# A change to a kernel

A Trainium2 kernel in Tile. Each change is traced through the code before it is run; then its result is given, and at the end why.

## The inputs

From the reference program:

~~~python
D_MODEL = 1024
BATCH = 1
SEQ = 512
DEPTH = 2
DEC_BATCH = 1
DEC_SEQ = 64
PAST_LEN = 512
CHUNK = 64
N_A_LAYERS = DEPTH // 2
N_B_LAYERS = DEPTH - N_A_LAYERS
CONV_WIDTH = 31
CONV_STATE = CONV_WIDTH - 1
N_HEADS = 16
HEAD_DIM = D_MODEL // N_HEADS
N_KV_HEADS = 4
GROUP = N_HEADS // N_KV_HEADS
D_FF = -(-8 * D_MODEL // (3 * 256)) * 256
Q_BLOCK = 128
EPS = 1e-6
kernel_name = "yoco_conformer_conv_stick_breaking_stream_step"
_drawn_inputs = setup_inputs
def setup_inputs(seed: int = 0) -> dict:
    key = jax.random.key(seed)
    ks = jax.random.split(key, 24)
    f32 = jnp.float32
    D, HD, KVD = D_MODEL, N_HEADS * HEAD_DIM, N_KV_HEADS * HEAD_DIM
    def nrm(k, shape, scale):
        return jax.random.normal(k, shape, f32) * scale
    def gain(k, shape):
        return 1.0 + 0.05 * jax.random.normal(k, shape, f32)
    return {
        "x_prompt": nrm(ks[0], (BATCH, SEQ, D), 1.0),
        "x_sample": nrm(ks[1], (DEC_BATCH, DEC_SEQ, D), 1.0),
        "state_conv": nrm(ks[2], (N_A_LAYERS, DEC_BATCH, CONV_STATE, D), 0.5),
        "cache_k": nrm(ks[3], (DEC_BATCH, PAST_LEN, N_KV_HEADS, HEAD_DIM), 1.0),
        "cache_v": nrm(ks[4], (DEC_BATCH, PAST_LEN, N_KV_HEADS, HEAD_DIM), 1.0),
        "a_norm_g": gain(ks[5], (N_A_LAYERS, D)),
        "conv_w_in": nrm(ks[6], (N_A_LAYERS, D, 2 * D), D ** -0.5),
        "conv_b_in": nrm(ks[7], (N_A_LAYERS, 2 * D), 0.02),
        "conv_w_dw": nrm(ks[8], (N_A_LAYERS, CONV_WIDTH, D), CONV_WIDTH ** -0.5),
        "conv_b_dw": nrm(ks[9], (N_A_LAYERS, D), 0.02),
        "conv_ln_g": gain(ks[10], (N_A_LAYERS, D)),
        "conv_ln_b": nrm(ks[11], (N_A_LAYERS, D), 0.02),
        "conv_w_out": nrm(ks[12], (N_A_LAYERS, D, D), D ** -0.5),
        "conv_b_out": nrm(ks[13], (N_A_LAYERS, D), 0.02),
        "kv_norm_g": gain(ks[14], (D,)),
        "w_kv": nrm(ks[15], (D, 2 * KVD), D ** -0.5),
        "b_norm_g": gain(ks[16], (N_B_LAYERS, D)),
        "w_q": nrm(ks[17], (N_B_LAYERS, D, HD), D ** -0.5),
        "w_o": nrm(ks[18], (N_B_LAYERS, HD, D), HD ** -0.5),
        "ffn_norm_g": gain(ks[19], (DEPTH, D)),
        "ffn_w_gu": nrm(ks[20], (DEPTH, D, 2 * D_FF), D ** -0.5),
        "ffn_w_down": nrm(ks[21], (DEPTH, D_FF, D), D_FF ** -0.5),
        "final_norm_g": gain(ks[22], (D,)),
    }
def setup_inputs(seed=0):
    import zlib
    import numpy as np
    out = dict(_drawn_inputs(seed))
    spreads = {}
    factors = {'conv_ln_b': 4.063, 'b_norm_g': 5.208}
    for name, (base, spread) in spreads.items():
        noise = np.random.default_rng([zlib.crc32(name.encode()), seed]).standard_normal(out[name].shape)
        drawn = base * np.exp(spread * noise) if base else spread * noise
        out[name] = __import__('jax').numpy.asarray(drawn.astype(out[name].dtype))
    for name, factor in factors.items():
        out[name] = (out[name] * factor).astype(out[name].dtype)
    return out
~~~

## The kernel

This version passes the check below. Parts that the changes do not touch are left out, as marked.

~~~python
import concourse.bass as bass
from concourse import mybir
F32 = mybir.dt.float32
F32R = mybir.dt.float32r
BF16 = mybir.dt.bfloat16
AF = mybir.ActivationFunctionType
ALU = mybir.AluOpType
E = mybir.EngineType
P = 128
D = 1024
NC = D // P
SEQ = 512
DEC = 64
T = SEQ + DEC
HA = T // 2
W = 31
# ... lines 17 to 24 left out
YW = UW - CS
# ... lines 26 to 33 left out
N_PE = (4, 6, 6, 8, 13, 12, 15, 16)
# ... lines 35 to 57 left out
ORDER = (0, 4, 1, 5, 2, 6, 3, 7)
DK = ((0, 6), (6, 14), (14, 22))
PAIRS = ((0, 4), (1, 5), (2, 6), (3, 7))
# ... lines 61 to 64 left out
FIRST = ((("b0", "b1"), ("b4", "b5")), (("b4", "b5"), ("b0", "b1")))
FIRST_ALONE = (("b2", "b3", "b0"), ("b2", "b3", "b4"))
# ... lines 67 to 74 left out
class Plan:
# ... lines 76 to 82 left out
        self.port = 0.0
    def op(self, eng, cost, fn, reads=(), writes=(), lat=0.0, group=None, bias=0.0, urgent=False, port=False):
        i, deps = len(self.ops), set()
        for k in reads:
            if k in self.w:
                deps.add(self.w[k])
            self.r.setdefault(k, []).append(i)
        for k in writes:
            deps.update(self.r.pop(k, ()))
            if k in self.w:
                deps.add(self.w[k])
            self.w[k] = i
        deps.discard(i)
        self.ops.append((eng, cost, fn, deps, lat, group, bias, urgent, port or eng == "Pool"))
        self.end.append(0.0)
    def edge(self, d, i):
        a, b = self.ops[d], self.ops[i]
        return a[4] + (self.SAME.get(a[0], 0.0) if a[0] == b[0] else max(0.2 if a[0] == "PE" else 0.0, self.TO.get(b[0], 0.2)))
    def order(self):
# ... lines 102 to 104 left out
        for i in range(n0, n):
# ... lines 106 to 108 left out
            for d in new:
                succ[d].append(i)
# ... lines 111 to 121 left out
        for i in range(n0, n):
            if not left[i]:
                ready.setdefault(self.ops[i][0], []).append(i)
        for _ in range(n - n0):
            best = None
            for e, lst in ready.items():
                if lst:
                    t = max(self.free.get(e, 0.0), min(avail[i] for i in lst))
# ... lines 130 to 146 left out
            for j in succ[i]:
                avail[j] = max(avail[j], self.end[i] + self.edge(i, j))
                left[j] -= 1
                if not left[j]:
                    ready.setdefault(self.ops[j][0], []).append(j)
# ... lines 152 to 158 left out
def build(tc, xT, vec, st, ck, cv, w_in, w_out, gu, down, wk, wv, wq, wo, yT, csp, css, kp, ks, vp, vs):
    nc = tc.nc
    from contextlib import ExitStack
    ctx = ExitStack()
    base = ctx.enter_context(tc.tile_pool(name="base", bufs=1))
    wpool = ctx.enter_context(tc.tile_pool(name="wpool", bufs=1))
    xpool = ctx.enter_context(tc.tile_pool(name="xpool", bufs=1))
    kpool = ctx.enter_context(tc.tile_pool(name="kpool", bufs=1))
    psum = []
    def psum_pool(name):
        if psum:
            psum.pop().close()
        psum.append(ExitStack())
        return psum[0].enter_context(tc.tile_pool(name=name, bufs=1, space=bass.MemoryType.PSUM, reuse_waits="tile"))
    pp = psum_pool("pp0")
    srcs, units, tile_units, jobs = [], [], {}, []
    def src(ap, n):
        srcs.append((ap, n))
        return len(srcs) - 1
    def direct(ap, n):
        i = src(ap, n)
        tile_units[i] = []
        for a in range(0, n, 512):
            tile_units[i].append(len(units))
            units.append(("raw", i, a, min(n - a, 512)))
    def fast(pairs, k, order=FAST):
        w, first = k * P, len(jobs)
        lo = [src(p[0], 2 * w) for p in pairs]
        up = [src(p[1], 2 * w) for p in pairs]
        jobs.extend((i0, i1, k, {}) for i0, i1 in zip(lo, up))
        for m in order:
            for j in range(first, len(jobs)):
                i0, i1, _, us = jobs[j]
                us[m] = len(units)
                units.append({1: ("raw", i0, 0, w), 2: ("raw", i0, w, w), 4: ("raw", i1, w, w)}.get(m, ("sum", j, m, w)))
    def ffn_srcs(l):
        direct(gu[l, 0], 1024)
        direct(gu[l, NF], 1024)
# ... lines 197 to 203 stand in the diff
                if last:
                    for m in PAIRS[3]:
                        direct(down[l, m][:, a * P : b * P], (b - a) * P)
    ends = []
    for c in range(NC):
        for o in (NC, 0):
            direct(w_in[c + o], 1024)
    ends.append((len(srcs), len(units)))
    for m in ORDER:
        direct(w_out[m], 1024)
    ffn_srcs(0)
    ends.append((len(srcs), len(units)))
    for t in range(2):
        direct(wk[t], 1024)
    for t in range(2):
        direct(wv[t], 1024)
    for m in range(NC):
        direct(wq[m], 1024)
    for m in range(NC):
        direct(wo[0, m], 512)
    ends.append((len(srcs), len(units)))
    for m in ORDER:
        direct(wo[1, m], 512)
    ffn_srcs(1)
    ends.append((len(srcs), len(units)))
    h_all = base.tile([P, NC, T], F32, name="h")
    h = [h_all[:, c, :] for c in range(NC)]
    X = {}
    def load_raw(i, tag):
        ap, n = srcs[i]
        X[("raw", i)] = t = wide(tag).tile([P, 1024], F32, name=f"wr{i}", tag=tag)
        nc.sync.dma_start(t[:, :n], ap)
    def wide(tag):
        return wpool if tag in WPOOL else cur[0]
    vecs = base.tile([P, NV], F32, name="vecs")
    nc.sync.dma_start(vecs[:, :V_DW], vec[:, :V_DW])
    first = wpool.tile([P, 1024], F32, name="wr0", tag="wr0")
# ... lines 241 to 265 left out
        X[key] = (pool or cur[0]).tile(list(shape), dt, name="_".join(map(str, key)), tag=tag)
        return X[key]
    cur = [base]
    def act(n, scaled=True):
        return 0.186 + n * 0.000834 if scaled else 0.16 + n * 0.000715
    def dve(n, ptr=False):
        return n / 960 + (0.13 if ptr else 0.07)
# ... lines 273 to 278 left out
    def newps(key, tag):
        if isinstance(tag, tuple):
            def f():
                X[key] = [tile(key + (q,), t, (P, 512), pool=pp) for q, t in enumerate(tag)]
            op("PE", 0.0, f, writes=list(tag))
        else:
            op("PE", 0.0, lambda: tile(key, tag, (P, 1024), pool=pp), writes=both(tag))
    def table(name, reads=()):
# ... lines 287 to 293 left out
    for u, (kind, i, _, _) in enumerate(units):
# ... lines 295 to 301 left out
    def advance():
# ... lines 303 to 311 left out
        while pos["unit"] < len(units):
# ... lines 313 to 322 left out
            for q in list(raw_at):
                if last_use[q] == u:
                    free["wr"].append(raw_at.pop(q))
# ... lines 326 to 328 left out
    def sum_op(j, m, tag, x, y, sub=True):
        n = jobs[j][2] * P
        def f(e):
            t = tile(("S", j, m), tag, (P, 512))
            eng(e).tensor_tensor(t[:, :n], x[1](), y[1](), op=ALU.subtract if sub else ALU.add)
# ... lines 334 to 352 left out
    def sum_after(j, m):
        i0, _, k, _ = jobs[j]
        n = k * P
        if m == 6:
            t = X[("St", j, 6)]
            def f(e):
                X[("S", j, 3)] = v = X[("S", j, 6)]
                eng(e).tensor_tensor(v[:, :n], X[("raw", i0)][:, n : 2 * n], v[:, :n], op=ALU.subtract)
            op(S_ENG[3], cst(S_ENG[3], n), lambda: f(S_ENG[3]), reads=[raw_at[i0]], writes=[t], port=True)
        else:
            free["S"].append(X[("St", j, m)])
    def split_unit(u, tag):
# ... lines 365 to 367 left out
        if kind == "sum":
# ... lines 369 to 371 left out
            def get():
                return X[("S", i, a)][:, :n]
        else:
            st = (raw_at[i], int(a > 0))
            le = lo_eng[0]
            def get():
# ... lines 378 to 383 left out
        def hi():
            if not bank:
                place()
            nc.scalar.activation(X[("w", u)][0][:, :n], get(), AF.Copy)
        def hi_bank():
            place()
            t = tile(("hp", u), bank, (P, 512), F32R, pool=pp)
            nc.scalar.activation(t[:, :n], get(), AF.Copy)
        def lo():
            a, b = X[("hp", u) if bank else ("w", u)], X[("w", u)][1]
            a = a if bank else a[0]
            eng(le).tensor_tensor(b[:, :n], get(), a.bitcast(F32)[:, :n], op=ALU.subtract)
        if bank:
            le = "DVE"
            op("ACT", act(n, False), hi_bank, reads=[st], writes=[bank, th, tl])
            op("ACT", act(n, False), hi, reads=[st], writes=[th])
            op(le, cst(le, n), lo, reads=[st, bank], writes=[tl])
        else:
            op("ACT", act(n, False), hi, reads=[st], writes=[th, tl])
            op(le, cst(le, n), lo, reads=[st, th], writes=[tl], port=True)
# ... lines 404 to 407 left out
    def drop(*us):
        for u in us:
            free["w"].append(unit_at[u])
        advance()
    def take():
        while pos["tile"] not in tile_units:
            pos["tile"] += 1
        pos["tile"] += 1
        return pos["tile"] - 1
# ... lines 417 to 421 left out
    def by_part(tag):
        return [(tag, 0), (tag, 1)]
# ... lines 424 to 429 left out
    def by_half(x):
        return [tuple(t[:, a : a + w] for t in x) for (a, w) in HALVES]
# ... lines 432 to 437 left out
    def mm_ops(dst, tag, wi, xkeys, start=True, stop=True, halves=(0, 1), xdeps=None, order=None, keep=False):
        n = len(xkeys)
        for q, k in enumerate(order or range(n)):
            xk, u = xkeys[k], tile_units[wi][k // 4]
            def f(k=k, xk=xk, u=u, q=q):
                hi, lo = X[("w", u)]
                o = full(X[dst])
                s = slice(k % 4 * P, (k % 4 + 1) * P)
                for j in range(3):
                    for hf in halves:
                        v = X[xk][hf]
                        xh, xl = v() if callable(v) else v
                        nc.tensor.matmul(
                            o[hf], (hi, hi, lo)[j][:, s], (xh, xl, xh)[j],
                            start=(start and q == 0 and j == 0), stop=(stop and q == n - 1 and j == 2),
                        )
            deps = xdeps(xk) if xdeps else [xk + ("h",), xk + ("l",)]
            if isinstance(tag, tuple):
                out = [tag[hf] for hf in halves]
            else:
                out = [tag] if len(halves) == 2 else [(tag, halves[0])]
            op("PE", 3 * len(halves) * pe(HA), f, reads=wkeys(u) + deps, writes=out, group=None if wi < 2 * NC else (wi, halves))
        if not keep:
            drop(*tile_units[wi])
# ... lines 462 to 526 left out
    def sums_op(key, tag, parts, halves=(0, 1), segs=None, bias=99.0):
        for j, (t, dep) in enumerate(parts):
            def f(j=j, t=t):
                for hf in halves:
                    o = full(X[key])[hf]
                    for i, (q, a, n) in enumerate(segs[hf] if segs else ((0,) + HALVES[hf],)):
# ... lines 533 to 537 left out
    def split_x(c, g):
        def hi():
            a, b = (xpool.tile([P, T], F32R, name=f"x{p}{c}_{g}", tag=f"x{p}{c}") for p in "hl")
            X[("xt", c)] = (a, b)
            X[("x", c)] = by_half((a, b))
            nc.scalar.activation(a, h[c], AF.Copy, scale=col(g + c))
        def lo():
            a, b = X[("xt", c)]
            nc.vector.scalar_tensor_tensor(b, h[c], col(g + c), a.bitcast(F32), op0=ALU.mult, op1=ALU.subtract)
        op("ACT", act(T), hi, reads=H(c) + ["vecs"], writes=[("x", c, "h")] + by_part(f"xh{c}") + by_part(f"xl{c}"))
        op("DVE", dve(T, True), lo, reads=H(c) + [("x", c, "h")], writes=[("x", c, "l")], port=True)
    xkeys = [("x", c) for c in range(NC)]
    def add_h(m, key, tag, bias=None):
        def f():
            for p, (a, n) in zip(full(X[key]), HALVES):
                hs = h[m][:, a : a + n]
                if bias is None:
                    nc.vector.tensor_tensor(hs, p, hs, op=ALU.add)
                else:
                    nc.vector.scalar_tensor_tensor(hs, p, col(bias), hs, op0=ALU.add, op1=ALU.add)
        op("DVE", dve(T, bias is not None) + 0.07, f, reads=tags(tag), writes=H(m))
    conv_pool = ExitStack()
    cp = conv_pool.enter_context(tc.tile_pool(name="conv", bufs=1, reuse_waits="tile"))
# ... lines 561 to 565 left out
    prs = [0]
# ... lines 567 to 570 left out
    def warm(n):
        newps(("warm",), "p2")
# ... lines 573 to 579 left out
    for c in range(NC):
        sqx.append(cp.tile([P, YW], F32, name=f"sqx{c}", tag=f"y{c}")[:, :T])
# ... lines 582 to 590 left out
    wi = take()
    newps(("pg", 0), "p0")
    mm_ops(("pg", 0), "p0", wi, xkeys)
    newps(("cs",), "p3")
# ... lines 595 to 597 left out
        op(e, cst(e, T), f, reads=[("y", b)], writes=[("y", a)], port=True)
# ... lines 599 to 602 left out
    op("ACT", 0.36, lambda: nc.scalar.activation(dw2[:, :, 0], vecs[:, V_DW:NV], AF.Copy), reads=["vecdw"], writes=["dwh"])
    op("DVE", 0.33, lambda: nc.vector.tensor_tensor(dw2[:, :, 1], vecs[:, V_DW:NV], dwf[:, :, 0], op=ALU.subtract), reads=["dwh"], writes=["dwl"], port=True)
    def taps(c):
        ts = [t for t in range(W) if t % 2 or t // 2 >= N_PE[c]]
        return ts[: len(ts) - N_POOL[c]], ts[len(ts) - N_POOL[c] :]
# ... lines 608 to 638 left out
    def conv(c):
# ... lines 640 to 643 left out
        def hi():
            nc.scalar.activation(tile(("uh", c), "uh", (P, UW), F32R), X[("u", c)], AF.Copy)
        def lo():
            nc.vector.tensor_tensor(tile(("ul", c), "ul", (P, UW), F32R), X[("u", c)], X[("uh", c)].bitcast(F32), op=ALU.subtract)
        op("ACT", act(UW, False), hi, reads=[ut], writes=["uh"])
        op("DVE", dve(UW), lo, reads=[ut, "uh"], writes=["ul"], port=True)
        n = N_PE[c]
        for i in range(n):
            k = c * W + 2 * i
            def f(i=i, k=k):
                d = tile(("dg", c, i), f"dg{i}", (P, 2, P), F32R)
                for j in range(2):
                    nc.scalar.activation(d[:, j, :], ident, AF.Copy, scale=dwf[:, k, j : j + 1])
# ... lines 657 to 665 left out
        newps(("py", c), yt)
        for i in range(n):
            def f(i=i):
                d, uh, ul = X[("dg", c, i)], X[("uh", c)], X[("ul", c)]
                for j, (a, b) in enumerate(((0, uh), (0, ul), (1, uh))):
# ... lines 671 to 676 left out
        for i, t in enumerate(dts):
# ... lines 678 to 685 left out
        for i, t in enumerate(pts):
            m = prs[0] % N_PR
            prs[0] += bool(i)
            def f(i=i, t=t, m=m):
# ... lines 690 to 692 left out
                else:
                    nc.scalar.activation(tile(("pr", c, i), f"pr{m}", (P, YW)), src, AF.Copy, scale=wt)
# ... lines 695 to 709 left out
        op("DVE", dve(YW), lambda: nc.vector.tensor_tensor(X[dst], X[dst], X[src], op=ALU.add), reads=[sk], writes=[dk], port=True)
# ... lines 711 to 716 left out
            op("DVE", dve(YW), lambda: nc.vector.tensor_tensor(tile(("ys",), "ys", (P, YW)), X[("y", 0)], X[("y", 1)], op=ALU.add), reads=[("y", 0), ("y", 1)], writes=["ys"], port=True)
# ... lines 718 to 729 left out
    for c in range(NC):
        if c:
            wi = take()
            newps(("pg", c), "p0")
            mm_ops(("pg", c), "p0", wi, xkeys)
        gate(c)
        wi = take()
        newps(("pa", c), "p1")
        mm_ops(("pa", c), "p1", wi, xkeys)
        glu(c)
        if c == K_AT:
            newps(("pk",), "p0")
# ... lines 742 to 745 left out
            op("ACT", act(YW, False), lambda: nc.scalar.activation(tile(("kneg",), "kneg", (P, YW)), X[("pk",)][:, YO : YO + YW], AF.Copy), reads=["p0"], writes=["kneg"])
            op("DVE", dve(YW, True), lambda: nc.vector.scalar_tensor_tensor(X[("ys",)], X[("kneg",)], 4.0, X[("ys",)], op0=ALU.mult, op1=ALU.add), reads=["kneg"], writes=["ys"], port=True)
# ... lines 748 to 751 left out
    newps(("cl",), "p0")
    newps(("cl2",), "p1")
# ... lines 754 to 762 left out
    def g():
        nc.vector.scalar_tensor_tensor(var(), X[("cl2",)][:, O0 : O0 + T], 1.0 / D, var(), op0=ALU.mult, op1=ALU.subtract)
    op("ACT", act(T), f, reads=["p0"], writes=["ta"], urgent=True)
    op("DVE", dve(T, True), g, reads=["p1"], writes=["ta"], urgent=True)
    op("DVE", 0.08 + T / 1920, lambda: nc.vector.tensor_scalar(var(), var(), 0.0, EPS, op0=ALU.max, op1=ALU.add), writes=["ta"], urgent=True, port=True)
# ... lines 768 to 771 left out
    def f():
        nc.scalar.activation(tile(("nm",), "nm", (P, T)), X[("cl",)][:, O0 : O0 + T], AF.Copy, scale=-1.0 / D)
    if ZF_POOL:
        op("ACT", act(T, False), f, reads=["p0"], writes=["nm"])
    for c in range(NC):
        zt = f"pr{prs[0] % N_PR}"
        prs[0] += 1
# ... lines 779 to 796 left out
        def hi(c=c):
            a, b = (xpool.tile([P, T], F32R, name=f"z{p}{c}", tag=f"x{p}{c}") for p in "hl")
            X[("z", c)] = by_half((a, b))
            X[("zt", c)] = (a, b)
            nc.scalar.activation(a, X[("zf", c)][:, :T], AF.Copy)
        def lo(c=c):
            a, b = X[("zt", c)]
            nc.vector.tensor_tensor(b, X[("zf", c)][:, :T], a.bitcast(F32), op=ALU.subtract)
# ... lines 805 to 813 left out
        op("ACT", act(T, False), hi, reads=[zt], writes=[("x", c, "h"), ("x", c, "l"), ("z", c, "h")], urgent=c == 0)
        op("DVE", dve(T), lo, reads=[zt, ("z", c, "h")], writes=[("z", c, "l")], urgent=c == 0, port=True)
# ... lines 816 to 822 left out
    def single(order="fx"):
        for q in order:
            if spots[q]:
                return spots[q].pop(0)
        raise AssertionError("no place")
    def give(tag):
        spots[tag[0]].append(tag)
    def spot_tile(key, tag, dt=F32):
        return tile(key, tag, (P, T), dt, pool=xpool if tag[0] == "x" else None)
    def operands(res, gk, srcs_, engs, order, last=False, plain=False):
        lo_h, up_h = slice(0, HA), slice(HA, T)
        res.extend({} for _ in srcs_)
        def pair(c, name, get, reads, prods, two):
# ... lines 836 to 838 left out
            else:
                tags = [single(order) for _ in range(1 + two)]
            hk, lk = ([(tags[0], 0)], [(tags[0], 1)]) if len(tags) == 1 else map(by_part, tags)
            def hi():
                if not two:
                    t = spot_tile(k, tags[0], F32R)
                    X[k] = (t[:, lo_h], t[:, up_h])
                elif len(tags) == 1:
                    t = tile(k, tags[0], (P, 2, T), F32R, pool=kpool)
                    X[k] = (t[:, 0, :], t[:, 1, :])
                else:
                    X[k] = tuple(spot_tile(k + (q,), t, F32R) for q, t in enumerate(tags))
                nc.scalar.activation(X[k][0], get(), AF.Copy)
            def lo():
                a, b = X[k]
                nc.vector.tensor_tensor(b, get(), a.bitcast(F32), op=ALU.subtract)
            n = T if two else HA
            op("ACT", act(n, False), hi, reads=reads, writes=hk + lk)
            op("DVE", dve(n), lo, reads=reads + hk, writes=lk, port=True)
            use = [len(prods)]
            for q, p in enumerate(prods):
                sl = slice(q * HA, q * HA + HA)
                res[c][p] = ((lambda k=k, sl=sl: tuple(t[:, sl] if two else t for t in X[k])), hk + lk, use, tags)
        def sums(c):
            lo_src, up_src, (l0, l1), (u0, u1), _ = srcs_[c]
            ta, tb = single(order), single(order)
            ka, kb = (gk, c, "ta"), (gk, c, "tb")
            def t1(e):
                spot_tile(ka, ta)
                e.tensor_tensor(X[ka][:, lo_h], lo_src()[:, up_h], lo_src()[:, lo_h], op=ALU.subtract)
            def t7(e):
                e.tensor_tensor(X[ka][:, up_h], up_src()[:, up_h], lo_src()[:, up_h], op=ALU.subtract)
            def t6(e):
                spot_tile(kb, tb)
                e.tensor_tensor(X[kb][:, lo_h], up_src()[:, up_h], X[ka][:, lo_h], op=ALU.subtract)
            def t4(e):
                e.tensor_tensor(X[kb][:, up_h], up_src()[:, lo_h], X[kb][:, lo_h], op=ALU.subtract)
            lst = (
                (t1, [l0, l1], by_part(ta)), (t7, [l1, u1], [(ta, 1)]),
                (t6, [u1, (ta, 0)], by_part(tb)), (t4, [u0, (tb, 0)], [(tb, 1)]),
# ... lines 879 to 881 left out
            pair(c, "b57", lambda: X[ka], by_part(ta), (5, 7), True)
            give(ta)
            pair(c, "b64", lambda: X[kb], by_part(tb), (6, 4), True)
            give(tb)
        for c, (lo_src, up_src, (l0, l1), uk, _) in enumerate(srcs_):
            yield 1 + 3 * plain
            if plain:
                pair(c, "b2", up_src, uk, (2, 3), True)
                pair(c, "b12", lambda lo_src=lo_src: lo_src()[:, up_h], [l1], ("12",), False)
            pair(c, "b1", lambda lo_src=lo_src: lo_src()[:, lo_h], [l0], (1,), False)
        for c in range(len(srcs_)):
            yield 6
            sums(c)
        for c, (lo_src, up_src, (_, l1), uk, done) in enumerate(srcs_):
            yield 2 + last
            if not plain:
                pair(c, "b2", up_src, uk, (2, 3), True)
            if last:
                pair(c, "b12", lambda lo_src=lo_src: lo_src()[:, up_h], [l1], ("12",), False)
            for t in done:
                give(t)
    todo_ = []
    def prepare_operands(reserve=0, force=False):
        while todo_:
            gen, need = todo_[0]
            if need and not force and len(spots["x"]) + len(spots["f"]) - reserve < need:
                break
            need = next(gen, None)
            if need is None:
                todo_.pop(0)
            else:
                todo_[0] = (gen, need)
    def product(j, m, ops_, bank, start):
        u = jobs[j][3][m]
        for q, o in enumerate(ops_):
            get, deps, use, tags = o[m]
            def f(q=q, get=get):
                hi, lo = X[("w", u)]
                xh, xl = get()
                out = X[("j", j, bank)][:, :HA]
                s = slice(q * P, q * P + P)
                for i, (a, b) in enumerate(((hi, xh), (hi, xl), (lo, xh))):
# ... lines 924 to 928 left out
    def used(ops_, m):
        for o in ops_:
            _, _, use, tags = o[m]
            use[0] -= 1
            if not use[0]:
                for t in tags:
                    give(t)
    jn = [0]
    def run_jobs(ops_, evacs, last, banks=("b0", "b1", "b2", "b3", "b4", "b5"), order=FAST):
        js = range(jn[0], jn[0] + len(evacs))
        jn[0] += len(evacs)
        for q, j in enumerate(js):
            for i, bank in enumerate("ABC"):
                X[("jb", j, bank)] = tag = banks[3 * q + i]
                op("PE", 0.0, lambda j=j, bank=bank, tag=tag: tile(("j", j, bank), tag, (P, 512), pool=pp), writes=[tag])
        for m in order:
# ... lines 945 to 948 left out
            if last:
                used(ops_, m)
                prepare_operands()
    def ffn(l, mixer, g_next, nrm_next, x_busy, k_busy):
# ... lines 953 to 955 left out
        free["wr"].append("wr3")
# ... lines 957 to 963 left out
        r0t = single()
        xt, xops = {}, []
        def scale():
            newps(cs, ("b6", "b7"))
            sums_op(cs, ("b6", "b7"), [(lambda: nrm.ss(0), "ss0")])
            def f():
                r0 = spot_tile(("r0", l), r0t)
# ... lines 971 to 975 left out
            op("ACT", act(T) + 0.19, f, reads=["b6", "b7", "tbl"], writes=by_part(r0t))
            op("ACT", act(T), g, reads=["tbl"], writes=by_part(r0t))
        def rest():
# ... lines 979 to 992 left out
            op("DVE", dve(T), g, reads=by_part(r0t), writes=["sq1"], port=True)
            op("DVE", dve(T), g, reads=by_part(r0t), writes=["sq1"], port=True)
# ... lines 995 to 997 left out
            give(r0t)
        def scaled(m):
            xt[m] = single()
            def f():
                nc.vector.scalar_tensor_tensor(spot_tile(("xs", l, m), xt[m]), h[m], col(V_FG + l * NC + m), X[("r0", l)], op0=ALU.mult, op1=ALU.mult)
            op("DVE", dve(T, True), f, reads=H(m) + by_part(r0t), writes=by_part(xt[m]), port=True)
        def x_operands(c):
            res = []
            todo_.append((operands(res, ("x", l, c), [
                ((lambda: X[("xs", l, c)]), (lambda: X[("xs", l, c + 4)]), by_part(xt[c]), by_part(xt[c + 4]), (xt[c], xt[c + 4]))
            ], TX_ENG, "fx", plain=True), 0))
            prepare_operands(force=True)
            xops.extend(res)
        if l:
            for i, m in enumerate(ORDER[:4]):
                nrm.add_to(0, not i, m)
            scale()
        for i, m in enumerate(ORDER):
# ... lines 1016 to 1021 left out
            if l or i > 2:
                for q in ORDER[:4] if i == 3 and not l else (m,):
# ... lines 1024 to 1027 left out
        hbanks.extend(("b6", "b7"))
# ... lines 1029 to 1031 left out
        at = []
        def gate_up(m, evacs):
            tg, tu = single("xf"), single("xf")
            kg, ku = ("t1", l, m), ("a", l, m)
            lo, up = slice(0, HA), slice(HA, T)
            at.append(tu)
            def copy(k, tag, sl, get, bank, first):
                part = int(sl.start > 0)
                def f():
                    t = spot_tile(k, tag) if first else X[k]
                    nc.scalar.activation(t[:, sl], get(), AF.Copy)
                op("ACT", act(HA, False), f, reads=[bank], writes=by_part(tag) if first else [(tag, part)])
            def add(k, tag, sl, get, bank):
                part = int(sl.start > 0)
                op("DVE", dve(HA), lambda: nc.vector.tensor_tensor(X[k][:, sl], get(), X[k][:, sl], op=ALU.add), reads=[bank], writes=[(tag, part)])
            def evac(p, get, bank):
                if p in ("t0", "t1", "a0", "a1"):
                    copy(*((kg, tg) if p[0] == "t" else (ku, tu)), (lo, up)[int(p[1])], get, bank, p[1] == "0")
                elif p == 1:
                    copy(kg, tg, lo, get, bank, True)
                elif p == 7:
                    copy(ku, tu, up, get, bank, True)
                elif p == 6:
                    copy(ku, tu, lo, get, bank, False)
                elif p == 2:
                    add(kg, tg, lo, get, bank)
                elif p == 5:
                    add(ku, tu, up, get, bank)
                elif p == 4:
                    add(ku, tu, lo, get, bank)
                else:
                    copy(kg, tg, up, get, bank, False)
            evacs.append(evac)
            def scale_by(k):
                nc.gpsimd.tensor_tensor(X[k], X[k], r, op=ALU.mult)
            def finish():
                op("Pool", pool(T), lambda: scale_by(kg), reads=["r"], writes=by_part(tg))
                op("ACT", act(T, False), lambda: nc.scalar.activation(X[kg], X[kg], AF.Silu), reads=["tbl"], writes=by_part(tg))
                op("Pool", pool(T), lambda: scale_by(ku), reads=["r"], writes=by_part(tu))
                op("DVE", dve(T), lambda: nc.vector.tensor_tensor(X[ku], X[ku], X[kg], op=ALU.mult), reads=by_part(tg), writes=by_part(tu), port=True)
# ... lines 1072 to 1077 stand in the diff
            def val(m):
                return lambda: X[("a", l, m)]
            ts = [(val(m), val(m + n), by_part(at[m]), by_part(at[m + n]), (at[m], at[m + n])) for m in range(a, a + n)]
            todo_.append((operands(aops[g], ("a", l, g), ts, T_ENG, ("xf", "xf", "fx")[g], l == 1 and g == 2), 0))
        def plain(m, tags_):
            for q, o in enumerate(xops):
                X[("px", l, q)] = [o[1][0], o["12"][0]]
                X[("px", l, q + 4)] = [o[2][0], o[3][0]]
            def deps(xk):
                o = xops[xk[2] % 4]
                return o[1][1] + o["12"][1] if xk[2] < 4 else o[2][1]
            evacs = []
            finish = gate_up(m, evacs)
            for q, tag in enumerate(tags_):
                wi = take()
                newps(("pg", l, q), tag)
                mm_ops(("pg", l, q), tag, wi, [("px", l, c) for c in range(NC)], xdeps=deps, order=ORDER)
            for q, tag in enumerate(tags_):
                for hf in range(2):
                    evacs[0](("t", "a")[q] + str(hf), lambda q=q, hf=hf: full(X[("pg", l, q)])[hf], tag[hf])
            used(xops, "12")
            return finish
        plain(0, FIRST[l])()
        evacs = []
        finish = gate_up(1, evacs)
        run_jobs(xops, evacs, False, FIRST_ALONE[l], ALONE)
        finish()
        for m in range(2, NF, 2):
# ... lines 1106 to 1112 stand in the diff
                f()
        prepare_operands(force=True)
        table("natural_log_exp_and_others")
        def down_evac(pair):
            a, b = pair
            def evac(p, get, bank):
                m, hf = {1: (a, 0), 7: (b, 1), 6: (b, 0), 2: (a, 0), 5: (b, 1), 4: (b, 0), 3: (a, 1)}[p]
                sl = slice(hf * HA, hf * HA + HA)
                op("DVE", dve(HA), lambda: nc.vector.tensor_tensor(h[m][:, sl], get(), h[m][:, sl], op=ALU.add), reads=[bank], writes=[("h", m, hf)])
            return evac
        def finished(m):
            nrm_next.add(m, "DVE" if l == 1 and m in FIN_DVE else "Pool")
            if l == 1:
                out_gain(m)
# ... lines 1127 to 1133 stand in the diff
                run_jobs(aops[g], [down_evac(p) for p in prs], prs == PAIRS[2:])
                if g == 2 and len(prs) == 2:
                    for p in prs:
                        for m in p:
                            finished(m)
            prepare_operands(force=True)
        if g_next is not None:
            for m in ORDER:
                split_x(m, g_next)
        else:
            tail(l, aops[2], nrm_next, finished)
        flush()
        section()
        pool_.close()
    hg = {}
    def out_gain(m):
        if m in Y_POOL:
            hg[m] = single("xf")
            def f():
                nc.scalar.activation(spot_tile(("hg", m), hg[m]), h[m], AF.Copy, scale=col(V_FIN + m))
            op("ACT", act(T), f, reads=H(m), writes=by_part(hg[m]))
    def tail(l, ops_, nrm, finished):
        n = len(ops_)
        for q, o in enumerate(ops_):
            X[("ax", q)] = [o[1][0], o["12"][0]]
            X[("ax", n + q)] = [o[2][0], o[3][0]]
        axk = [("ax", q) for q in range(2 * n)]
        def deps(xk):
            o = ops_[xk[1] % n]
            return o[1][1] + o["12"][1] if xk[1] < n else o[2][1]
        for q in PAIRS[2]:
            finished(q)
        m, m2 = PAIRS[3]
        tag = {m: ("b3", "b4"), m2: ("b0", "b1")}
        wi = {q: take() for q in (m, m2)}
        for q in (m, m2):
            newps(("pd", q), tag[q])
        op("ACT", 0.0, lambda: nrm.ss(1), writes=both("ss1"))
        op("ACT", 0.0, lambda: tile(("sqc",), "sq1", (P, 5 * P), pool=base), writes=["sq1"])
        for hf, (a, n_) in enumerate(HALVES):
            sl = slice(a, a + n_)
            for q in (m, m2):
                mm_ops(("pd", q), tag[q], wi[q], axk, halves=(hf,), xdeps=deps, keep=not hf)
                def f(q=q, hf=hf, sl=sl):
                    nc.vector.tensor_tensor(h[q][:, sl], full(X[("pd", q)])[hf], h[q][:, sl], op=ALU.add)
# ... lines 1179 to 1187 left out
            for q in range(NC // 2):
                yk, yt = ("yo", q, hf), single("xf")
                def mk(yk=yk, yt=yt):
                    X[yk] = spot_tile(yk, yt).rearrange("p (c t) -> p c t", c=2)
                op("DVE", 0.0, mk, writes=by_part(yt))
                for c in (2 * q, 2 * q + 1):
# ... lines 1194 to 1199 left out
                    if c in Y_POOL:
                        op("Pool", pool(n_), f, reads=by_part(hg[c]) + [("r", hf)], writes=[(yt, c % 2)])
# ... lines 1202 to 1205 left out
                op("SP", 0.6, out, reads=by_part(yt), lat=2.0)
    def w_out_tile(i, m):
        tag = (("b4", "b5"), ("b2", "b3"), ("b0", "b1"))[i % 3]
        wi = take()
        k = ("po", m)
        newps(k, tag)
        mm_ops(k, tag, wi, [("z", c) for c in range(NC)], xdeps=lambda xk: [xk + ("h",), xk + ("l",)] + by_part(f"xh{xk[1]}") + by_part(f"xl{xk[1]}"))
        add_h(m, k, tag, V_BOUT + m)
# ... lines 1214 to 1246 left out
    nkv.rstd(("b4", "b5"))
    rc = att.tile([P, 5], F32, name="rc")
    op("PE", 0.0, lambda: tile(("rc",), "b7", (P, 512), pool=pp), writes=["b7"])
    def columns():
        for i, t in enumerate(TB):
            nc.tensor.matmul(X[("rc",)][:, i : i + 1], r[:, t : t + P], ident[:, 0:1], start=(i == 0), stop=True, skip_group_check=True)
    op("PE", 0.53, columns, reads=["r"], writes=["b7"])
    op("DVE", 0.1, lambda: nc.vector.tensor_copy(rc, X[("rc",)][:, 0:5]), reads=["b7"], writes=["rc"])
    op("Pool", 4.0, consts, writes=both("hs0") + both("hs1"))
    op("DVE", 1.5, consts2, reads=["hs0", "hs1"], writes=["consts", "sq0"], port=True)
    for t in range(2):
        ft, ht, lt = (("ob0", "ob1", "ob2"), ("ob3", "ob0", "ob1"))[t]
        wi = take()
        tag = (("b0", "b1"), ("b2", "b3"))[t]
        newps(("pk", t), tag)
        mm_ops(("pk", t), tag, wi, xkeys, order=ORDER)
# ... lines 1263 to 1273 left out
        def hi(t=t, ht=ht):
            nc.scalar.activation(tile(("kh", t), ht, (P, KW), F32R)[:, :KW], X[("kf", t)][:, :KW], AF.Copy)
        def lo(t=t, lt=lt):
            nc.vector.tensor_tensor(
                tile(("kl", t), lt, (P, KW), F32R)[:, :KW], X[("kf", t)][:, :KW], X[("kh", t)].bitcast(F32)[:, :KW], op=ALU.subtract
            )
# ... lines 1280 to 1288 left out
        op("ACT", act(KW, False), hi, reads=[ft], writes=[ht])
        op("DVE", dve(KW), lo, reads=[ft, ht], writes=[lt], port=True)
# ... lines 1291 to 1293 left out
    def vsplit(b, src, deps):
        def hi():
            nc.scalar.activation(by_head(vv[b], 4)[:, :, 0::3, :], by_head(src(), 2), AF.Copy)
        def lo():
            v = by_head(vv[b], 4)
            nc.vector.tensor_tensor(v[:, :, 1:3, :], by_head(src(), 2), v.bitcast(F32)[:, :, 0::3, :], op=ALU.subtract)
        op("ACT", act(256, False), hi, reads=list(deps), writes=[("v", b)])
        op("DVE", dve(256), lo, reads=list(deps), writes=[("v", b)], port=True)
# ... lines 1302 to 1307 left out
    vt = ["b6", "b7", "b4", "b5", "b2"]
    for i, tag in enumerate(vt):
        op("PE", 0.0, lambda i=i, tag=tag: tile(("pv", i), tag, (P, 512), pool=pp), writes=[tag])
    for w in range(2):
        wi = take()
        for i, tb in enumerate(TB):
            def f(w=w, wi=wi, i=i, tb=tb):
                o = X[("pv", i)][:, 0:256]
                for k in range(4):
                    wh_, wl_ = X[("w", tile_units[wi][k // 2])]
                    kk = slice(k % 2 * 256, k % 2 * 256 + 256)
                    xh, xl = X[("xt", 4 * w + k)]
                    for j, (a, b) in enumerate(((xh, wh_), (xl, wh_), (xh, wl_))):
# ... lines 1321 to 1325 left out
            op("PE", 12 * pe(256), f, reads=wkeys(tile_units[wi][0]) + wkeys(tile_units[wi][1]) + deps, writes=[vt[i]])
        drop(*tile_units[wi])
# ... lines 1328 to 1350 left out
    def queries(j, tag):
        wi = take()
        k = ("pq", j)
        newps(k, tag)
        mm_ops(k, tag, wi, xkeys)
# ... lines 1356 to 1365 left out
    def split_q(i, deps, src, n):
        tag = f"qd{2 * i % 3}"
        def hi():
            q = tile(("qd", 2 * i), tag, (P, 2, SEQ), F32R)
            nc.scalar.activation(q[:, 0, :n], src(), AF.Copy)
        def lo():
            q = X[("qd", 2 * i)]
            eng(Q_LO).tensor_tensor(q[:, 1, :n], src(), q.bitcast(F32)[:, 0, :n], op=ALU.subtract)
        op("ACT", act(n, False), hi, reads=deps, writes=[tag])
        op(Q_LO, cst(Q_LO, n), lo, reads=deps, writes=[tag], port=True)
# ... lines 1376 to 1387 left out
    def split_first():
        for e in range(2):
            tag = f"qd{e}"
            rows = slice(64 * e, 64 * e + 64)
            for o in (rows.start, 64 - rows.start):
                def hi(e=e, o=o, tag=tag, rows=rows):
                    if o == rows.start:
                        tile(("qd", e), tag, (P, 2, SEQ), F32R)
                    nc.scalar.activation(X[("qd", e)][o : o + 64, 0, :], X[("q", 0)][rows, :SEQ], AF.Copy)
                def lo(e=e, o=o, rows=rows):
                    q = X[("qd", e)]
                    nc.vector.tensor_tensor(q[o : o + 64, 1, :], X[("q", 0)][rows, :SEQ], q.bitcast(F32)[rows, 0, :], op=ALU.subtract)
                part = o // 64
                op("ACT", act(SEQ, False), hi, reads=["ss1"], writes=[(tag, "h", part)] + ([tag] if o == rows.start else []), urgent=True)
                op("DVE", dve(SEQ), lo, reads=["ss1", (tag, "h", e)], writes=[(tag, "l", part)], urgent=True, port=True)
# ... lines 1403 to 1406 left out
    banks = ["b3", "b6", "b4", "b5", "b2"]
# ... lines 1408 to 1423 left out
    def parts(key, tag, tk, tt, sl, le, he="DVE"):
        n = sl.stop - sl.start
        def hi():
            o = place(key, tag, (P, 2, 256 if key[0] == "a" else SEQ), F32R)[:, 0, sl]
            if he == "ACT":
                nc.scalar.activation(o, X[tk][:, sl], AF.Copy)
            else:
                nc.vector.tensor_copy(o, X[tk][:, sl])
        def lo():
            q = X[key]
            eng(le).tensor_tensor(q[:, 1, sl], X[tk][:, sl], q.bitcast(F32)[:, 0, sl], op=ALU.subtract)
        if he == "ACT":
            op("ACT", act(n, False), hi, reads=[tt], writes=both(tag))
        else:
            op("DVE", 0.08 + n / 1920, hi, reads=[tt], writes=both(tag), port=True)
        op(le, cst(le, n), lo, reads=[tt, (tag, 0)], writes=[(tag, 1)], port=True)
    def oplace(j):
        return [f"ob{j}"] if j < 4 else [("k", 0)] if j < 6 else [("x", j, "h"), ("x", j, "l")]
    def stages(un):
        z, sp, later, at = [None] * 3, [], [], [[], [], []]
# ... lines 1444 to 1472 left out
        def stage_s(pi):
# ... lines 1474 to 1489 left out
            for (b, o, q0, q1) in un.pieces[pi]:
                sp.append((b, o, q0, q1, key, tag))
            if pi == 0:
# ... lines 1493 to 1498 left out
                later.append((ak, atag))
        def stage_t(pi):
            zz, zk = z[pi]
            mms, deps = [], set()
            for (b, o, q0, q1) in un.pieces[pi]:
# ... lines 1504 to 1507 left out
                for (b2, o2, p0, p1, key, tag) in sp[2 if pi else 0 :]:
                    if b2 >= b:
                        deps.update((tag, x) for x in range(2))
                        s0, s1 = max(q0, p0), min(q1, p1)
                        for x in range(2):
                            mms.append((o + s0 - q0, s1 - s0, b2 == b, key, x, o2 + s0 - p0))
            def f():
                for i, (a, n, same, key, x, c) in enumerate(mms):
# ... lines 1516 to 1520 left out
        def stage_e(pi):
# ... lines 1522 to 1528 left out
            for (b, o, q0, q1) in un.pieces[pi]:
                at[pi].append((b, o, q0, q1, key, tag))
        def stage_v(pi):
            off = 256 * un.t + 128 * un.e
            n = len(at[pi])
            def f():
                av = X[(vb,)]
                for i, (b, o, q0, q1, key, tag) in enumerate(at[pi]):
# ... lines 1537 to 1541 left out
            deps = sorted({(s[5], q) for s in at[pi] for q in range(2)}) + [("v", un.vb + s[0]) for s in at[pi]]
            op("PE", sum(2 * pe(s[3] - s[2]) for s in at[pi]), f, reads=deps, writes=[vb])
# ... lines 1544 to 1547 left out
            def shift():
                nc.scalar.activation(oc[m, :w], X[(vb,)][c, :w], AF.Copy)
# ... lines 1550 to 1556 left out
            for (j, a, b, o) in jobs:
                def hi(j=j, a=a, b=b, o=o):
                    if ("oh", j) not in X:
                        if j < 6:
                            o2 = tile(("ob", j), f"ob{j}" if j < 4 else f"k{j - 4}", (P, KW), F32R, pool=None if j < 4 else kpool)
                            X[("oh", j)], X[("ol", j)] = o2[:, 0:T], o2[:, T:KW]
                        else:
                            X[("oh", j)], X[("ol", j)] = (xpool.tile([P, T], F32R, name=f"o{q}{j}", tag=f"x{q}{j}") for q in "hl")
                        X[("o", j)] = by_half((X[("oh", j)], X[("ol", j)]))
                    nc.vector.tensor_copy(X[("oh", j)][:, a:b], oc[:, o : o + b - a])
                def lo(j=j, a=a, b=b, o=o):
                    nc.gpsimd.tensor_tensor(
                        X[("ol", j)][:, a:b], oc[:, o : o + b - a], X[("oh", j)].bitcast(F32)[:, a:b], op=ALU.subtract
                    )
# ... lines 1571 to 1608 left out
    def oproj(i, m, tag):
        wi = take()
# ... lines 1611 to 1656 left out
def _prep(x_prompt, x_sample, state_conv, cache_k, cache_v, a_norm_g, conv_w_in, conv_b_in, conv_w_dw, conv_b_dw,
# ... lines 1658 to 1682 left out
    a = dict(
# ... lines 1684 to 1691 left out
        down=np.stack([tiles(ffn_w_down[i]) for i in range(2)]),
# ... lines 1693 to 1727 left out
~~~

## The check

Each version is built for the chip and then run in the instruction-level simulator with its race detector on. The run must end, and the outputs must be finite and agree with the reference within bounds. A version can fail by a data race, a semaphore race, a deadlock, NaN or inf, wrong values, a read of memory that it has not written, or a refusal by the build. The simulator fills memory that was never written with NaN and refuses most reads of bytes that still belong to an earlier tile. Tile gives a tile its slot at its first write; tiles of one tag take their slots in the order in which the code first writes them, while other ready work may be reordered; a deadlock over slots is found when the kernel is built.

## Change 1, to the kernel above

~~~diff
--- before.py
+++ after.py
@@ -197,7 +197,10 @@
         fast([(gu[l, 1], gu[l, 1 + NF])], 4, ALONE)
         for m in range(2, NF, 2):
             fast([(gu[l, q], gu[l, q + NF]) for q in (m, m + 1)], 4)
-        for g, (a, b) in enumerate(DK):
+        a, b = DK[0]
+        for m in ORDER:
+            direct(down[l, m][:, a * P : b * P], (b - a) * P)
+        for a, b in DK[1:]:
             for prs in PAIRS[:2], PAIRS[2:]:
                 last = l == 1 and b == NF and prs == PAIRS[2:]
                 fast([[down[l, m][:, a * P : b * P] for m in p] for p in (prs[:1] if last else prs)], (b - a) // 2)
@@ -1072,6 +1075,25 @@
                 give(tg)
             return finish
         aops = [[], [], []]
+        atags, adeps = [], {}
+        def plain_operands():
+            for m in range(*DK[0]):
+                yield 2
+                tags_ = [single(), single()]
+                atags.extend(tags_)
+                k = ("ap", l, m)
+                def hi(m=m, k=k, tags_=tags_):
+                    X[("at", l, m)] = ts = [spot_tile(k + (q,), t, F32R) for q, t in enumerate(tags_)]
+                    X[k] = by_half(ts)
+                    nc.scalar.activation(ts[0], X[("a", l, m)], AF.Copy)
+                def lo(m=m):
+                    a, b = X[("at", l, m)]
+                    nc.vector.tensor_tensor(b, X[("a", l, m)], a.bitcast(F32), op=ALU.subtract)
+                keys = [by_part(t) for t in tags_]
+                op("ACT", act(T, False), hi, reads=by_part(at[m]), writes=keys[0] + keys[1])
+                op("DVE", dve(T), lo, reads=by_part(at[m]) + keys[0], writes=keys[1], port=True)
+                adeps[k] = keys[0] + keys[1]
+                give(at[m])
         def a_operands(g):
             a, b = DK[g]
             n = (b - a) // 2
@@ -1106,7 +1128,7 @@
             evacs = []
             finish = [gate_up(q, evacs) for q in (m, m + 1)]
             if m == NF - 2:
-                a_operands(0)
+                todo_.append((plain_operands(), 0))
                 prepare_operands()
             run_jobs(xops, evacs, m == NF - 2)
             for f in finish:
@@ -1127,7 +1149,17 @@
         for g in range(3):
             if g < 2:
                 a_operands(g + 1)
-            for prs in PAIRS[:2], PAIRS[2:]:
+            if not g:
+                for i, m in enumerate(ORDER):
+                    tag = (("b0", "b1"), ("b2", "b3"), ("b4", "b5"))[i % 3]
+                    prepare_operands()
+                    wi, k = take(), ("pd", l, m, 0)
+                    newps(k, tag)
+                    mm_ops(k, tag, wi, [("ap", l, q) for q in range(*DK[0])], xdeps=adeps.get)
+                    add_h(m, k, tag)
+                for t in atags:
+                    give(t)
+            for prs in (PAIRS[:2], PAIRS[2:]) if g else ():
                 if l == 1 and g == 2 and prs == PAIRS[2:]:
                     prs = prs[:1]
                 prepare_operands()
~~~

### Trace

1. The diff, hunk by hunk.
- Hunk 1: group `DK[0]` = (0, 6) of `down[l, m]` becomes eight `direct` sources of 768 columns in `ORDER`; `fast` jobs remain for `DK[1:]`. Touches `srcs`, `units`, `tile_units`, `jobs`.
- Hunk 2: new generator `plain_operands`: for m in 0..5 two spots from `single()`, F32R tiles [128, 576], `hi` on ACT, `lo` on DVE, `adeps`, `atags`, `give(at[m])`.
- Hunk 3: at `m == NF - 2`, `a_operands(0)` is replaced by queueing `plain_operands()`.
- Hunk 4: for g = 0, eight `mm_ops` into bank pairs b0/b1, b2/b3, b4/b5, `add_h` into `h[m]`, then `give(atags)`; `run_jobs` only for g = 1, 2.

2. Do weight units match the slices? D_FF = 2816, so NF = 22. `direct(ap, 768)` runs a = 0, 512: unit 0 has 512 columns, unit 1 has 256. `mm_ops` takes `u = tile_units[wi][k // 4]` and `s = slice(k % 4 * P, ...)`. k = 0..3 read unit 0 at 0:512; k = 4, 5 read unit 1 at 0:128 and 128:256, inside the 256 columns written by `[:, :n]`. The raw tile is [128, 1024] loaded `t[:, :n]` with n = 768; key `(raw_at[i], int(a > 0))` covers both units. For l = 1 the tail already uses k // 4 over 1024 columns; here the short unit is never read past 256.

3. Does `take()` return the right tiles? It skips sources not in `tile_units`. In `ffn(0)`: `plain(0)` takes `gu[0,0]` and `gu[0,NF]`; the next `take()` skips the fast gate sources and lands on `down[0, 0]`, then 4, 1, 5, 2, 6, 3, 7, the same `ORDER` as the consuming loop. Next come `wk`; for l = 1 the two tail tiles of `PAIRS[3]`. Order of use equals order of listing.

4. Job counter: per layer 1 + 20 gate jobs, then down jobs. Hunk 1 removes four jobs for g = 0, and hunk 4 removes the two `run_jobs` calls of two evacs each that advanced `jn[0]` by four. For l = 0: j = 0..20 gate, 21..24 g = 1, 25..28 g = 2. `aops[1]` has 4 operands, `(14 - 6) // 2` = 4 in `fast`. The counts agree.

5. Are `X[("a", l, m)]` and `at[m]` ready when the generator reads them? `at.append(tu)` runs in `gate_up`, so `at[0..21]` exist at m = 20. Activations 0..5 were finished in trips m ≤ 4; the last write is `X[ku] * X[kg]` with `writes=by_part(tu)`, and `hi` has `reads=by_part(at[m])`, so the plan orders it behind. The tile is fully written: evacs 6/4 fill `lo`, 7/5 fill `up`.

6. Slot reuse of `at[m]`. `give(at[m])` follows the recording of `hi` and `lo`, both readers of `by_part(at[m])`. A later taker writes `by_part(tag)` at its first write, and `deps.update(self.r.pop(k, ()))` puts it after both readers. Trip m = 0: takes two spots, returns one; the net is minus one per trip. A trip m + 1 may take `at[m]` as `tags_[1]`: its `hi` makes the tile, with `writes=keys[0] + keys[1]`, after `lo(m)`. No trip can take its own source, since `give` is the last line.

7. Engine legality. `hi` writes F32R from ACT with Copy; `lo` is a DVE subtract with two SBUF inputs both starting at partition 0, `a.bitcast(F32)`. Matmul operands are F32R halves of 288 columns from `by_half(ts)`, which on a list of two tiles yields `(xh, xl)` per half; `v() if callable(v) else v` unpacks it. Output 288 ≤ 512 fp32, one bank per half. `xdeps=adeps.get` returns four keys.

8. Is `adeps` complete before `mm_ops`? `prepare_operands(force=True)` after the gate loop drains `todo_` with `next` until `None`, so all six trips are recorded. `single()` raises "no place" if none is free. Compare demand at that point: the old group 0 ended with 3 operand sets of b1 (1 spot), b57, b64, b2 (2 spots each, unless the left-out lines 836 to 838 place a pair in a `k` tile), 7 × 3 = 21 spots with six sources given back, net at most 15. The new one holds 12 with six given back, net 6, and never uses `k` places. If the old code put up to eight pairs in `k` tiles, its net from `x` and `f` would be about 5 to 7, with a transient peak in `sums` of `ta`, `tb`; the new peak is 5 + 2 = 7. By the forced call all `xops` spots have been returned by `used`, the `"12"` ones at the end of `plain(0)` and the others in the last `run_jobs`. The sizes of the spot lists are left out, so the total cannot be formed; the demand is of the same size or smaller.

9. Group 1 operands. `a_operands(1)` is queued at g = 0; each `prepare_operands()` advances only while `need` spots are free. `give(atags)` precedes `prepare_operands(force=True)`, so 12 spots return before the forced drain. A new writer of such a spot depends on the matmul ops, which read `adeps` keys, by the same `r.pop` line. No cycle: the eight matmul groups need only `ap` tiles and weight units, which come before the g = 1 sums in `units`.

10. PSUM. Trip 0: m = 0 in b0/b1; `newps` has `writes=list(tag)`, ordered after the evacs of job 19, which read b0..b2. Each `f` writes `tag[hf]`; `start` is set at q = 0, j = 0 for each half, each half in its own bank, so the two halves' groups do not meet the limit in the Trainium skill, "PSUM — Partial Sum Buffer", that two accumulation groups open at once in the same bank × quadrant cannot both use `first_mm`. Trip 3: m = 5 back in b0/b1, after `add_h(0)` with `reads=tags(tag)`. Trip 7: m = 7 in b2/b3. The g = 1 `run_jobs` makes tiles with `writes=[tag]`, after the last `add_h`. `tags` and `full` are left out; `w_out_tile` calls them with identical tuples. Key `("pd", l, m, 0)` differs from the tail's `("pd", q)`.

11. Values. `add_h(m, k, tag)` with no bias adds sum over k-blocks 0..5 of hi·xh + hi·xl + lo·xh to both halves, `writes=H(m)`. `down_evac` later writes `("h", m, hf)`; `H` is left out, and the l = 0 mixer's `add_h` already orders `h` through it. The split matches the plain form in `tail`, where blocks a..b map to activations a..b in order. The sum equals the removed group.

12. Raw and unit slots. A direct source needs one `wr` slot, freed at `last_use`, and two `w` units, freed by `drop`; the 1024-column sources in this section need the same. `advance` is mostly left out.

13. Weighing. No race, stale read or wrong index turned up. The riskiest new access is the F32R tile made in a spot just given back by `give(at[m])` or `give(atags)`, closed by `writes=keys[0] + keys[1]` and the first-write `by_part` keys. The remaining risk is a "no place" at a forced drain, which rests on left-out counts and lower demand. The forecast is a pass.

Verdict before the run: it passes the check (chance of passing: 80 in 100).

### Result

The version passed the check. It also gave the right result on a Trainium2 chip.

## Why change 1 passed

A near version deadlocked:

~~~text
DeadlockException: Deadlock detected!
Tile wr72_6627 (needed by I-6628, InstDMACopy from kernel.py::238) is waiting for a slot of tag 'wr2' of pool 'wpool' (bufs=1); all of that tag's slots are held by wr68_6273.
Tile ('a', 0, 2)_1_ta_6457 (needed by I-6458, InstTensorTensor from kernel.py::871) is waiting for a slot of tag 'f6' of pool 'act0' (bufs=1); all of that tag's slots are held by ap_0_3_0_6416.
Tile pd_0_1_0_1_6618 (needed by I-6620, InstMatmult from kernel.py::453) is waiting for a slot of tag 'b5' of pool 'pp1' (bufs=1); all of that tag's slots are held by j_20_C_6568.
[cut]
~~~

From that version to this one:

~~~diff
--- before.py
+++ after.py
@@ -1076,5 +1076,5 @@
             return finish
         aops = [[], [], []]
-        atags = []
+        atags, adeps = [], {}
         def plain_operands():
             for m in range(*DK[0]):
@@ -1091,6 +1091,7 @@
                     nc.vector.tensor_tensor(b, X[("a", l, m)], a.bitcast(F32), op=ALU.subtract)
                 keys = [by_part(t) for t in tags_]
-                op("ACT", act(T, False), hi, reads=by_part(at[m]), writes=keys[0] + keys[1] + [k + ("h",)])
-                op("DVE", dve(T), lo, reads=by_part(at[m]) + keys[0], writes=keys[1] + [k + ("l",)], port=True)
+                op("ACT", act(T, False), hi, reads=by_part(at[m]), writes=keys[0] + keys[1])
+                op("DVE", dve(T), lo, reads=by_part(at[m]) + keys[0], writes=keys[1], port=True)
+                adeps[k] = keys[0] + keys[1]
                 give(at[m])
         def a_operands(g):
@@ -1155,5 +1156,5 @@
                     wi, k = take(), ("pd", l, m, 0)
                     newps(k, tag)
-                    mm_ops(k, tag, wi, [("ap", l, q) for q in range(*DK[0])])
+                    mm_ops(k, tag, wi, [("ap", l, q) for q in range(*DK[0])], xdeps=adeps.get)
                     add_h(m, k, tag)
                 for t in atags:
~~~

The weak point is the reuse of the twelve `atags` spots after `give(t)`. The rule comes from the code: in `Plan.op` a writer waits for earlier readers only under the same key, `deps.update(self.r.pop(k, ()))`. The next taker of a spot writes `by_part(tag)`, so the g = 0 matmuls must read those keys. `adeps[k] = keys[0] + keys[1]` with `xdeps=adeps.get` does that, as `w_out_tile` does with `by_part(f"xh{xk[1]}")`.

The near version used the default `[xk + ("h",), xk + ("l",)]`. A new writer of the spot then waited only for `hi` and `lo`, and the plan could issue it ahead of the matmuls. The message shows this. I-6458, the `t1` write of tile `('a', 0, 2)_1_ta`, wants `f6` (bufs=1), held by `ap_0_3_0`. That tile is released only after all eight groups read it, and the group for m = 1 has a later id, I-6620. That matmul waits for `b5`, held by `j_20_C_6568`, whose evacuation likely stands behind I-6458; the message is cut there. `wr72` waiting on `wr2` is likely a consequence. The deadlock was found in the build, so no program reached a chip. This version passed and was also right on a chip.

The trace in hindsight. The forecast was right. Step 9 decided it: a new writer "depends on the matmul ops, which read `adeps` keys". Step 13 credits the wrong line for `give(atags)`: "closed by `writes=keys[0] + keys[1]`" also stood in the deadlocked version; `xdeps=adeps.get` closes it. Step 8 is false in "net ... about 5 to 7": with eight pairs in `k` tiles the old code holds 21 − 16 = 5, net 5 − 6 = −1, below the new 6, so "same size or smaller" and step 13's "lower demand" were unsupported. Step 9 is false in "need only `ap` tiles and weight units": the groups also need their PSUM banks, as the wait for `b5` in the message shows. Step 5's "evacs 6/4 fill `lo`, 7/5 fill `up`" does not hold for activation 0, which `plain(0)` fills through the `a0` and `a1` copies. Step 10's "after the last `add_h`" holds only bank by bank: each g = 1 job tile is ordered after the last `add_h` that reads its own bank. The pass settles the "no place" doubt. Steps 8, 10, 11 and 12 rested on left-out lines: the spot lists, `tags`, `full`, `H`, `advance`.

To carry over. When a change hands single-slot tiles back with `give` after new matmuls have used them, check that those matmuls list in `reads` the very keys that the next taker of the slot writes. Keys private to the operand order the producer before the reader but leave the next writer free to be issued first.
